# Tail of the second feed-forward block and the final normalisation: chunking of the output projection, PSUM budget for the RMS statistics, engine split and final scaling

A Trainium2 kernel in Tile, reviewed for correctness before it was run.

## The reference

~~~python
import jax, jax.numpy as jnp
from jax import lax
import numpy as np
D_MODEL = 1024
BATCH = 1
SEQ = 512
DEPTH = 2
DEC_BATCH = 8
DEC_SEQ = 16
PAST_LEN = 512
CHUNK = 64
LEFT_CHUNKS = 8
BAND_LEFT = LEFT_CHUNKS * CHUNK
BAND = BAND_LEFT + CHUNK
N_HEADS = 16
HEAD_DIM = D_MODEL // N_HEADS
CONV_WIDTH = 31
CONV_HIST = CONV_WIDTH - 1
FFN_HIDDEN = -(-8 * D_MODEL // (3 * 256)) * 256
REL_CLIP = 128
N_REL = 2 * REL_CLIP + 1
N_A_LAYERS = DEPTH // 2
N_B_LAYERS = DEPTH - N_A_LAYERS
EPS = 1e-6
NEG_INF = -1e30
kernel_name = "yoco_conformer_chunk_band_attention_stream_step"
def rms_norm(x, g):
    xf = x.astype(jnp.float32)
    y = xf * lax.rsqrt(jnp.mean(xf * xf, axis=-1, keepdims=True) + EPS)
    return (y * g.astype(jnp.float32)).astype(x.dtype)
def layer_norm(x, g, b):
    xf = x.astype(jnp.float32)
    mu = jnp.mean(xf, axis=-1, keepdims=True)
    var = jnp.mean(jnp.square(xf - mu), axis=-1, keepdims=True)
    y = (xf - mu) * lax.rsqrt(var + EPS)
    return (y * g.astype(jnp.float32) + b.astype(jnp.float32)).astype(x.dtype)
def swiglu_ffn(h, g, w_in, w_out):
    a, b = jnp.split(rms_norm(h, g) @ w_in, 2, axis=-1)
    return h + (jax.nn.silu(a) * b) @ w_out
def conv_module(h, hist, g, w_pw1, b_pw1, w_dw, b_dw, ln_g, ln_b, w_pw2, b_pw2):
    a, gate = jnp.split(rms_norm(h, g) @ w_pw1 + b_pw1, 2, axis=-1)
    glu = a * jax.nn.sigmoid(gate)
    full = jnp.concatenate([hist.astype(glu.dtype), glu], axis=1)
    y = lax.conv_general_dilated(
        full, w_dw[:, None, :].astype(full.dtype), window_strides=(1,), padding="VALID",
        dimension_numbers=("NWC", "WIO", "NWC"), feature_group_count=D_MODEL) + b_dw
    y = jax.nn.silu(layer_norm(y, ln_g, ln_b))
    return h + y @ w_pw2 + b_pw2, full[:, -CONV_HIST:]
def rel_bias_band(table, n_q, n_k, left):
    dist = jnp.arange(n_q)[:, None] + left - jnp.arange(n_k)[None, :]
    idx = jnp.clip(dist, -REL_CLIP, REL_CLIP) + REL_CLIP
    return table[:, idx].astype(jnp.float32)
def band_attention_prompt(q, k, v, table):
    B, T, H, Dh = q.shape
    nc = T // CHUNK
    scale = HEAD_DIM ** -0.5
    pad = ((0, 0), (BAND_LEFT, 0), (0, 0), (0, 0))
    kp = jnp.pad(k, pad)
    vp = jnp.pad(v, pad)
    bias = rel_bias_band(table, CHUNK, BAND, BAND_LEFT)
    q_chunks = q.reshape(B, nc, CHUNK, H, Dh).transpose(1, 0, 2, 3, 4)
    def one_chunk(args):
        c, q_blk = args
        start = c * CHUNK
        k_blk = lax.dynamic_slice_in_dim(kp, start, BAND, axis=1)
        v_blk = lax.dynamic_slice_in_dim(vp, start, BAND, axis=1)
        s = jnp.einsum("bqhd,bkhd->bhqk", q_blk, k_blk).astype(jnp.float32) * scale + bias
        valid = (start - BAND_LEFT + jnp.arange(BAND)) >= 0
        s = jnp.where(valid[None, None, None, :], s, NEG_INF)
        p = jax.nn.softmax(s, axis=-1).astype(v_blk.dtype)
        return jnp.einsum("bhqk,bkhd->bqhd", p, v_blk)
    out = lax.map(one_chunk, (jnp.arange(nc), q_chunks))
    return out.transpose(1, 0, 2, 3, 4).reshape(B, T, H * Dh)
def band_attention_sample(q, k_all, v_all, table):
    B, S, H, Dh = q.shape
    W = k_all.shape[1] - S
    scale = HEAD_DIM ** -0.5
    bias = rel_bias_band(table, S, W + S, W)
    s = jnp.einsum("bqhd,bkhd->bhqk", q, k_all).astype(jnp.float32) * scale + bias
    p = jax.nn.softmax(s, axis=-1).astype(v_all.dtype)
    return jnp.einsum("bhqk,bkhd->bqhd", p, v_all).reshape(B, S, H * Dh)
def run_trunk(x, conv_hist, past_k, past_v,
              norm_conv, w_pw1, b_pw1, w_dw, b_dw, ln_g, ln_b, w_pw2, b_pw2,
              norm_kv, w_kv, norm_attn, w_q, w_o, rel_bias,
              norm_ffn, w_ffn_in, w_ffn_out, norm_final):
    B, T, _ = x.shape
    h = x
    new_hist = []
    k = v = None
    for l in range(DEPTH):
        if l < N_A_LAYERS:
            h, st = conv_module(h, conv_hist[l], norm_conv[l], w_pw1[l], b_pw1[l], w_dw[l],
                                b_dw[l], ln_g[l], ln_b[l], w_pw2[l], b_pw2[l])
            new_hist.append(st)
        else:
            if l == N_A_LAYERS:
                k, v = jnp.split(rms_norm(h, norm_kv) @ w_kv, 2, axis=-1)
                k = k.reshape(B, T, N_HEADS, HEAD_DIM)
                v = v.reshape(B, T, N_HEADS, HEAD_DIM)
            j = l - N_A_LAYERS
            q = (rms_norm(h, norm_attn[j]) @ w_q[j]).reshape(B, T, N_HEADS, HEAD_DIM)
            if past_k is None:
                o = band_attention_prompt(q, k, v, rel_bias[j])
            else:
                o = band_attention_sample(q, jnp.concatenate([past_k.astype(k.dtype), k], axis=1),
                                          jnp.concatenate([past_v.astype(v.dtype), v], axis=1),
                                          rel_bias[j])
            h = h + o @ w_o[j]
        h = swiglu_ffn(h, norm_ffn[l], w_ffn_in[l], w_ffn_out[l])
    return rms_norm(h, norm_final), jnp.stack(new_hist, axis=0), k, v
def setup_inputs(seed: int = 0) -> dict:
    key = jax.random.key(seed)
    ks = jax.random.split(key, 32)
    D, F, HD = D_MODEL, FFN_HIDDEN, N_HEADS * HEAD_DIM
    cache_rows = min(BAND_LEFT, PAST_LEN)
    def nrm(k, shape, scale):
        return jax.random.normal(k, shape, jnp.float32) * scale
    return {
        "x_prompt": nrm(ks[0], (BATCH, SEQ, D), 1.0),
        "x_sample": nrm(ks[1], (DEC_BATCH, DEC_SEQ, D), 1.0),
        "cache_conv": nrm(ks[2], (N_A_LAYERS, DEC_BATCH, CONV_HIST, D), 0.5),
        "cache_k": nrm(ks[3], (DEC_BATCH, cache_rows, N_HEADS, HEAD_DIM), 1.0),
        "cache_v": nrm(ks[4], (DEC_BATCH, cache_rows, N_HEADS, HEAD_DIM), 1.0),
        "norm_conv": 1.0 + nrm(ks[5], (N_A_LAYERS, D), 0.01),
        "w_pw1": nrm(ks[6], (N_A_LAYERS, D, 2 * D), D ** -0.5),
        "b_pw1": nrm(ks[7], (N_A_LAYERS, 2 * D), 0.01),
        "w_dw": nrm(ks[8], (N_A_LAYERS, CONV_WIDTH, D), CONV_WIDTH ** -0.5),
        "b_dw": nrm(ks[9], (N_A_LAYERS, D), 0.01),
        "ln_g": 1.0 + nrm(ks[10], (N_A_LAYERS, D), 0.01),
        "ln_b": nrm(ks[11], (N_A_LAYERS, D), 0.01),
        "w_pw2": nrm(ks[12], (N_A_LAYERS, D, D), D ** -0.5),
        "b_pw2": nrm(ks[13], (N_A_LAYERS, D), 0.01),
        "norm_kv": 1.0 + nrm(ks[14], (D,), 0.01),
        "w_kv": nrm(ks[15], (D, 2 * HD), D ** -0.5),
        "norm_attn": 1.0 + nrm(ks[16], (N_B_LAYERS, D), 0.01),
        "w_q": nrm(ks[17], (N_B_LAYERS, D, HD), D ** -0.5),
        "w_o": nrm(ks[18], (N_B_LAYERS, HD, D), HD ** -0.5),
        "rel_bias": nrm(ks[19], (N_B_LAYERS, N_HEADS, N_REL), 0.2),
        "norm_ffn": 1.0 + nrm(ks[20], (DEPTH, D), 0.01),
        "w_ffn_in": nrm(ks[21], (DEPTH, D, 2 * F), D ** -0.5),
        "w_ffn_out": nrm(ks[22], (DEPTH, F, D), F ** -0.5),
        "norm_final": 1.0 + nrm(ks[23], (D,), 0.01),
    }
def reference(x_prompt, x_sample, cache_conv, cache_k, cache_v,
              norm_conv, w_pw1, b_pw1, w_dw, b_dw, ln_g, ln_b, w_pw2, b_pw2,
              norm_kv, w_kv, norm_attn, w_q, w_o, rel_bias,
              norm_ffn, w_ffn_in, w_ffn_out, norm_final):
    weights = (norm_conv, w_pw1, b_pw1, w_dw, b_dw, ln_g, ln_b, w_pw2, b_pw2,
               norm_kv, w_kv, norm_attn, w_q, w_o, rel_bias,
               norm_ffn, w_ffn_in, w_ffn_out, norm_final)
    B, T, _ = x_prompt.shape
    zero_hist = jnp.zeros((N_A_LAYERS, B, CONV_HIST, D_MODEL), x_prompt.dtype)
    y_prompt, conv_prompt, k_full, v_full = run_trunk(x_prompt, zero_hist, None, None, *weights)
    keep = min(BAND_LEFT, T)
    k_prompt = k_full[:, T - keep:]
    v_prompt = v_full[:, T - keep:]
    y_sample, conv_sample, k_sample, v_sample = run_trunk(x_sample, cache_conv, cache_k, cache_v, *weights)
    return (y_prompt, y_sample, conv_prompt, conv_sample, k_prompt, v_prompt, k_sample, v_sample)
_drawn_inputs = setup_inputs
def setup_inputs(seed=0):
    import zlib
    import numpy as np
    out = dict(_drawn_inputs(seed))
    spreads = {}
    factors = {'norm_conv': 5.064,
     'b_pw1': 5.259,
     'b_dw': 3.99,
     'ln_g': 7.641,
     'ln_b': 7.876,
     'b_pw2': 4.632,
     'norm_kv': 23.48,
     'norm_attn': 33.34,
     'rel_bias': 10.666,
     'norm_ffn': 6.19,
     'norm_final': 33.823,
     'cache_k': 4.098,
     'cache_v': 8.0}
    for name, (base, spread) in spreads.items():
        noise = np.random.default_rng([zlib.crc32(name.encode()), seed]).standard_normal(out[name].shape)
        drawn = base * np.exp(spread * noise) if base else spread * noise
        out[name] = __import__('jax').numpy.asarray(drawn.astype(out[name].dtype))
    for name, factor in factors.items():
        out[name] = (out[name] * factor).astype(out[name].dtype)
    return out
~~~

## The kernel before

This version passed the check below.

Parts that the change does not touch are left out, as marked.

~~~python
from contextlib import ExitStack
import concourse.bass as bass
import concourse.tile as tile
from concourse import mybir
from concourse._compat import with_exitstack
from concourse.masks import make_identity
F32 = mybir.dt.float32
F32R = mybir.dt.float32r
AF = mybir.ActivationFunctionType
ALU = mybir.AluOpType
PSUM = bass.MemoryType.PSUM
P = 128
D = 1024
KT = D // P
F = 2816
FT = F // P
H = 16
NP = H // 2
DH = 64
T = 512
NB = 8
SB = 16
HT = 320
W = 31
HIST = W - 1
SEG = HIST + SB
GSW = 16 * SEG + 4
GPW = HIST + 384 + 2
RELW = 384
NT = T + NB * SB
EPS = 1e-6
NEG = -1e30
GR = ((0, 256), (256, 384))
TG = (slice(0, 256), slice(256, 640))
TH = (slice(0, HT), slice(HT, 2 * HT))
FS = ((0, 6), (6, 6), (12, 6))
FC = ((18, 4),)
FD = ((0, 6), (6, 6), (12, 6))
F1 = ((0, 6), (6, 6), (12, 5), (17, 5))
CH = 6
NPL = 3
WE = "vpvp"
FP = (8, 4)
CM = 6
HP = 2000
LATE = (0, 1)
CUT, LCUT = 8, 7
PO = {2: 0, 4: 1, 7: 2}
PL1 = ((0, 2, 2, 2, 2, 2, 2, 2), (0, 0, 0, 3, 0, 0, 0, 2))
PL2 = (2, 2)
PFA = 3
PFB = 3
SQ = 'aaaaaaaa'
C01 = 4
NB1 = 2
SSQ = 'avavavav'
SCUT = 8
CB, QB, KB = 5, 1, 1
XPAD, WPAD, OPAD, HPAD = 0, 40, 16, 16
OG = (0, 1)
BO = "a0 s0 a1 s1 b0 b1 t0 p0 c0 t1 c1"
BL = "a0 s0 a1 s1 t0 b0 b1 c0 t1 c1 p0"
FG = (1, 0)
SSQ1 = 'ppapappp'
LNO = ((1, 5, 4, 3, 6, 0, 2, 7), (3, 5, 6, 4, 2, 7, 1, 0))
PLAN = ("a0 y a1 a2 a4 x a3 a5 a6 l04 p04 l05 d0213 a7 b0 p05 b1 l07 p07 l06 b2 q00 s0 p06 n0 b3 b4 b5 d145 l13 w0 b7 r0 p13 b6 f q16 s1 d101 d127 n1 f f w1 r1")
V_NCONV, V_BPW1, V_BDW, V_LNG, V_LNB, V_BPW2 = 0, 8, 24, 32, 40, 48
V_NKV, V_NATT, V_NFFN, V_NFIN, V_N = 56, 64, 72, 88, 96
V_DW, V_DW4, V_NDW = 0, KT * W, KT * W + KT * 32
@with_exitstack
def tile_trunk(ctx, tc, xT, vecs, hist, w_pw1, w_pw2, w_in0, w_out0, w_in1, w_out1,
               w_kq, w_v, w_o, rel, kc, vc, y_out, convp_out, convs_out, k_out, v_out):
    nc = tc.nc
    cst = ctx.enter_context(tc.tile_pool(name="cst", bufs=1))
    wp = ctx.enter_context(tc.tile_pool(name="wp", bufs=2))
    w2s = ExitStack()
    w2 = w2s.enter_context(tc.tile_pool(name="w2", bufs=2, space=PSUM))
    uid = [0]
    tps = ExitStack()
    mm = tps.enter_context(tc.tile_pool(name="mm0", bufs=4, space=PSUM))
    tp = tps.enter_context(tc.tile_pool(name="tp0", bufs=2))
    def nm(s):
        uid[0] += 1
        return f"{s}_{uid[0]}"
    def mmt(n=512):
        return mm.tile([P, n], F32, tag="mm", name=nm("mm"))
    def w2t():
        return w2.tile([P, 1024], F32, tag="w2", name=nm("w2"))
    h = cst.tile([P, KT, NT], F32, name="h", tag="h")
    def load_x(g):
        g0, n = GR[g]
        for k in range(0, KT, 4):
            nc.sync.dma_start(h[:, k:k + 4, g0:g0 + n], xT[g][:, k:k + 4, :])
    load_x(0)
    vec = cst.tile([P, V_N], F32, name="vec", tag="vec")
    nc.scalar.dma_start(vec, vecs[:, 0:V_N])
    ident = cst.tile([P, P], F32, name="ident", tag="ident")
    make_identity(nc, ident)
    onec = cst.tile([P, 1], F32, name="onec", tag="onec")
    nc.gpsimd.memset(onec, 1.0 / D)
    mhalf = cst.tile([P, 4], F32, name="mhalf", tag="mhalf")
    nc.gpsimd.memset(mhalf, -0.5)
    bca = cst.tile([P, NT], F32, name="bca", tag="bca")
    hb1 = cst.tile([P, 2 * KT], F32, name="hb1", tag="hb1")
    nc.vector.tensor_scalar(out=hb1, in0=vec[:, V_BPW1:V_BPW1 + 2 * KT], scalar1=0.5,
                            scalar2=None, op0=ALU.mult)
    def col(base, i):
        return vec[:, base + i:base + i + 1]
    def wsplit(src, k, n, parts=1, pool=0, cuts=1, gains=None):
        raw = wp.tile([P, 2048], F32, tag="raw", name=nm("raw"))
        hi = wp.tile([P, 2048], F32R, tag="whi", name=nm("whi"))
        lo = wp.tile([P, 2048], F32R, tag="wlo", name=nm("wlo"))
        sz = k * n
        if parts > 1:
            nc.sync.dma_start(raw[:, :sz].rearrange("p (m c) -> p m c", m=parts), src)
        else:
            src = src if len(src.shape) == 2 else src.rearrange("p m c -> p (m c)")
            for i in range(cuts):
                a, b = sz * i // cuts, sz * (i + 1) // cuts
                nc.sync.dma_start(raw[:, a:b], src[:, a:b])
        if gains is not None:
            for a, b, gain in gains:
                nc.scalar.activation(out=hi[:, a:b], in_=raw[:, a:b], func=AF.Copy, scale=gain)
                nc.vector.scalar_tensor_tensor(out=lo[:, a:b], in0=raw[:, a:b], scalar=gain,
                                               in1=hi[:, a:b].bitcast(F32), op0=ALU.mult,
                                               op1=ALU.subtract)
            return hi, lo
        with tc.high_priority(offset=HP):
            for i in range(cuts):
                a, b = sz * i // cuts, sz * (i + 1) // cuts
                nc.scalar.activation(out=hi[:, a:b], in_=raw[:, a:b], func=AF.Copy)
                c = b - (b - a) * pool // 4
                for eng, a, b in ((nc.vector, a, c), (nc.gpsimd, c, b)):
                    if a < b:
                        eng.tensor_tensor(out=lo[:, a:b], in0=raw[:, a:b],
                                          in1=hi[:, a:b].bitcast(F32), op=ALU.subtract)
        return hi, lo
    def xsplit(src, hi, lo):
        nc.scalar.activation(out=hi, in_=src, func=AF.Copy)
        nc.vector.tensor_tensor(out=lo, in0=src, in1=hi.bitcast(F32), op=ALU.subtract)
    def new_xs(g):
        n = GR[g][1]
        t = cst.tile([P, 2, KT, n], F32R, tag=f"x{g}", name=nm("x"))
        return t[:, 0], t[:, 1]
    def mm3(ps, wts, xs):
        last = len(wts) - 1
        for i, ((wh, wl), (xh, xl)) in enumerate(zip(wts, xs)):
            nc.tensor.matmul(ps, wh, xh, start=(i == 0), stop=False)
            nc.tensor.matmul(ps, wl, xh, start=False, stop=False)
            nc.tensor.matmul(ps, wh, xl, start=False, stop=(i == last))
    def square(s, n, eng="a"):
        q = tp.tile([P, 384], F32, tag="sq", name=nm("sq"))
        if eng == "a":
            nc.scalar.activation(out=q[:, :n], in_=s, func=AF.Square)
        else:
            e = nc.vector if eng == "v" else nc.gpsimd
            e.tensor_tensor(out=q[:, :n], in0=s, in1=s, op=ALU.mult)
        return q[:, :n]
    def colmean(st, pieces, n, cut, tag, eng=nc.gpsimd):
        nt = n // P
        srcs = []
        prev = acc = None
        for s in pieces[:cut]:
            if prev is None:
                prev = s()
                continue
            if acc is None:
                acc = tp.tile([P, 384], F32, tag="acc", name=nm("acc"))
            eng.tensor_tensor(out=acc[:, :n], in0=prev, in1=s(), op=ALU.add)
            prev = acc[:, :n]
        if prev is not None:
            srcs.append(lambda: prev)
        srcs += pieces[cut:]
        w = len(srcs)
        for k, f in enumerate(srcs):
            s = f()
            for t in range(nt):
                nc.tensor.matmul(st[:, 512 + t * w + k:513 + t * w + k], s[:, t * P:(t + 1) * P],
                                 onec, start=True, stop=True)
        r = tp.tile([P, 4], F32, tag=tag, name=nm(tag))
        if w > 1:
            nc.vector.tensor_reduce(out=r[:, :nt],
                                    in_=st[:, 512:512 + nt * w].rearrange("p (t k) -> p t k", k=w),
                                    op=ALU.add, axis=mybir.AxisListType.X)
            return r, r[:, :nt]
        return r, st[:, 512:512 + nt]
    def spread(st, r, n):
        for t in range(n // P):
            nc.tensor.matmul(st[:, t * P:(t + 1) * P], r[:, t:t + 1].to_broadcast([P, P]), ident,
                             start=True, stop=True)
        return st[:, :n]
    def rstd_bc(pieces, n, engs=SQ, cut=CUT, r2=None, eng=nc.gpsimd):
        st = w2t()
        nt = n // P
        r, v = colmean(st, [lambda s=s, e=e: square(s, n, e) for s, e in zip(pieces, engs)], n,
                       cut, "rst", eng)
        nc.vector.tensor_scalar(out=r[:, :nt], in0=v, scalar1=EPS, scalar2=None,
                                op0=ALU.add)
        if r2 is None:
            r2 = tp.tile([P, 4], F32, tag="rst2", name=nm("rst2"))
        nc.gpsimd.tensor_tensor(out=r2[:, :nt], in0=r[:, :nt], in1=mhalf[:, :nt], op=ALU.pow)
        return spread(st, r2, n), r2
    def hp(g, k):
        g0, n = GR[g]
        return h[:, k, g0:g0 + n]
    def rms(g, gain, engs=SQ, cut=CUT, eng=nc.gpsimd):
        n = GR[g][1]
        bc, _ = rstd_bc([hp(g, k) for k in range(KT)], n, engs, cut, None, eng)
        xh, xl = new_xs(g)
        for k in range(KT):
            t = tp.tile([P, 384], F32, tag="n1", name=nm("n1"), bufs=NB1)
            nc.vector.scalar_tensor_tensor(out=t[:, :n], in0=hp(g, k), scalar=col(gain, k),
                                           in1=bc, op0=ALU.mult, op1=ALU.mult)
            xsplit(t[:, :n], xh[:, k, :], xl[:, k, :])
        return xh, xl, None, None
    def rms_late(g, gain, engs=SQ, cut=CUT):
        n = GR[g][1]
        xh, xl = new_xs(g)
        for k in range(KT):
            src = hp(g, k)
            if gain is not None:
                t = tp.tile([P, 384], F32, tag="n1", name=nm("n1"), bufs=NB1)
                nc.vector.tensor_scalar(out=t[:, :n], in0=src, scalar1=col(gain, k),
                                        scalar2=None, op0=ALU.mult)
                src = t[:, :n]
            xsplit(src, xh[:, k, :], xl[:, k, :])
        rt = cst.tile([P, 4], F32, tag=f"rt{g}", name=nm("rt"))
        bc, _ = rstd_bc([hp(g, k) for k in range(KT)], n, engs, cut, rt)
        b = bca[:, GR[g][0]:GR[g][0] + n]
        nc.scalar.activation(out=b, in_=bc, func=AF.Copy)
        return xh, xl, b, rt
    R0 = rms_late if LATE[0] else rms
    R1 = rms_late if LATE[1] else rms
    def xk(x, ks):
        return [(x[0][:, k, :], x[1][:, k, :]) for k in ks]
    def ffn_in(wsrc, j, xs, hid, jj, groups, pool):
        wh, wl = wsplit(wsrc[j], 16, P, pool=pool)
        for g in groups:
            n = GR[g][1]
            ps = []
            for ab in range(2):
                pt = mmt()
                mm3(pt[:, :n], [(wh[:, (ab * 8 + k) * P:(ab * 8 + k + 1) * P],
                                 wl[:, (ab * 8 + k) * P:(ab * 8 + k + 1) * P]) for k in range(KT)],
                    xk(xs[g], range(KT)))
                ps.append(pt[:, :n])
            bc = xs[g][2]
            with tc.high_priority(offset=HP):
                s = tp.tile([P, 384], F32, tag="t1", name=nm("t1"))
                t = tp.tile([P, 384], F32, tag="t2", name=nm("t2"))
                if bc is None:
                    nc.scalar.activation(out=s[:, :n], in_=ps[0], func=AF.Silu)
                    nc.vector.tensor_tensor(out=t[:, :n], in0=s[:, :n], in1=ps[1], op=ALU.mult)
                else:
                    nc.vector.tensor_tensor(out=s[:, :n], in0=ps[0], in1=bc, op=ALU.mult)
# ... lines 256 to 258 left out
                xsplit(t[:, :n], hid[g][0][:, jj, :], hid[g][1][:, jj, :])
    def out_tile(wts, ch, b, m, g, hid):
        wh, wl = wts
        n = GR[g][1]
# ... lines 263 to 265 left out
        with tc.high_priority(offset=HP):
            nc.vector.tensor_tensor(out=hp(g, m), in0=pt[:, :n], in1=hp(g, m), op=ALU.add)
    def ffn_out(wsrc, j0, ch, hid, groups, pool):
        mg = 4 if ch <= 4 else 2 if ch <= 8 else 1
        ws = []
# ... lines 271 to 282 left out
    def ffn(pool, w_in, w_out, xs, groups, chunks, pl=0, og=None, cm=CM, pad=(0, 0)):
        for j0, ch in chunks:
            hid = {}
            for g in groups:
                n = GR[g][1]
                t = pool[g].tile([P, pad[g] + 2 * cm * n], F32, tag=f"hid{g}", name=nm("hid"))
# ... lines 289 to 294 left out
    hp0 = hid0.enter_context(tc.tile_pool(name="hp0", bufs=1))
    cv = ExitStack()
    cp = cv.enter_context(tc.tile_pool(name="cp", bufs=1))
    dr = cv.enter_context(tc.tile_pool(name="dr", bufs=2, space=bass.MemoryType.DRAM))
    dwv = cp.tile([P, V_NDW], F32, name="dwv", tag="dwv")
    def load_hist(c0, c1):
        nc.sync.dma_start(gs[:, c0:c1, 0:8, :], hist[:, c0:c1])
    def dcol(i):
        return dwv[:, i:i + 1]
    gsf = cp.tile([P, KT, GSW], F32, name="gs", tag="gs")
# ... lines 305 to 308 left out
    gp = cp.tile([P, KT, GPW], F32, name="gp", tag="gp")
    nc.gpsimd.memset(gp[:, :, HIST + 384:], 0.0)
    i4 = cst.tile([P, 32 + XPAD], F32, name="i4", tag="i4")[:, 0:32]
# ... lines 312 to 314 left out
    y0 = hp0.tile([P, 2 * CM * 256], F32, tag="hid0", name="y0")
    y = [y0[:, 0:KT * 256].rearrange("p (k n) -> p k n", k=KT),
         cp.tile([P, KT, 384], F32, name="y1", tag="y")]
# ... lines 318 to 323 left out
    def glu(c, g, wh, wl):
# ... lines 325 to 332 left out
        with tc.high_priority(offset=HP):
            t = tp.tile([P, 384], F32, tag="t1", name=nm("t1"))
            nc.scalar.activation(out=t[:, :n], in_=ps[1], func=AF.Tanh, scale=0.5,
                                 bias=hb1[:, KT + c:KT + c + 1])
            a = tp.tile([P, 384], F32, tag="t2", name=nm("t2"))
# ... lines 338 to 351 left out
    def conv_pool(c, g):
        n = GR[g][1]
        for j in range(W):
# ... lines 355 to 365 left out
            pr = tp.tile([P, 384], F32, tag="cvt", name=nm("cvt"), bufs=2)
# ... lines 367 to 393 left out
    def conv_pe_load(c, g):
        w4 = cp.tile([P, 32, 32], F32, tag="w4", name=nm("w4"))
# ... lines 396 to 402 left out
        sc = dr.tile([P, GSW], F32, tag="sc", name=nm("sc"))
        nc.sync.dma_start(sc[:, 0:full], src[:, c, :])
        x4 = cp.tile([P, 4, GSW], F32, tag="x4", name=nm("x4"))
# ... lines 406 to 423 left out
    def conv_ln(g):
# ... lines 425 to 436 left out
        for c in range(KT):
            yc = y[g][:, c, :]
            nc.vector.tensor_tensor(out=yc, in0=yc, in1=bc, op=ALU.mult)
            s = tp.tile([P, 384], F32, tag="n1", name=nm("n1"), bufs=NB1)
# ... lines 441 to 502 left out
    hp1 = hid1.enter_context(tc.tile_pool(name="hp1", bufs=1))
# ... lines 504 to 513 left out
    am = aps.enter_context(tc.tile_pool(name="am", bufs=2, space=PSUM))
    mm = aps.enter_context(tc.tile_pool(name="mm1", bufs=2, space=PSUM))
    def amt():
        return am.tile([P, 512], F32, tag="am", name=nm("am"))
    ap = at.enter_context(tc.tile_pool(name="ap", bufs=1))
    sps = ExitStack()
    sp = sps.enter_context(tc.tile_pool(name="sp", bufs=2))
    qbd = []
    for i in range(2):
        q = ap.tile([P, NB, 2, SB], F32, name=f"qbd{i}", tag=f"qbd{i}")
        nc.gpsimd.memset(q, 0.0)
        qbd.append(q)
    t256 = cst.tile([P, H], F32, name="t256", tag="t256")
    L = P * RELW
    nc.sync.dma_start(t256, bass.AP(tensor=rel.tensor, offset=rel.offset, ap=[[0, P], [L, H]]))
    BP = ap.tile([P, 2, 512], F32, name="BP", tag="BP")
    nc.gpsimd.memset(BP[:, :, 0:256], 0.0)
    BS = ap.tile([P, 576], F32, name="BS", tag="BS")
    nc.gpsimd.memset(BS[:, 0:384], 0.0)
    nc.gpsimd.memset(BS[:, 512:576], NEG)
    ts_ = cst.tile([P, NP + WPAD], F32, name="t256s", tag="t256s")[:, 0:NP]
# ... lines 535 to 540 left out
    def bias_load(p):
# ... lines 542 to 550 left out
        bt = ap.tile([P, 160 + OPAD], F32, tag="bt", name=nm("bt"), bufs=1)
# ... lines 552 to 565 left out
    GKQ = [((2 * k + t) * P, (2 * k + t + 1) * P, col(base, k))
           for t, base in enumerate((V_NKV, V_NATT)) for k in range(KT)]
    GV = [(k * 256, (k + 1) * 256, col(V_NKV, k)) for k in range(KT)]
    SOFF = {3: 0, 2: 512, 0: 896, 1: 1024}
    POFF = (0, 512, 1024, 896)
    def softmax_rows(S, mx, sm, tiles):
        k = len(tiles)
        nb = ap.tile([P, 4], F32, tag="nb", name=nm("nb"), bufs=3)
# ... lines 574 to 578 left out
        rs = ap.tile([P, 4], F32, tag="rs", name=nm("rs"), bufs=3)
# ... lines 580 to 585 left out
    def proj_kq(p):
        wh, wl = wsplit(w_kq[p], 16, P, gains=GKQ)
        kt = ap.tile([P, NT], F32, tag="kt", name=nm("kt"), bufs=2)
        qt = ap.tile([P, NT], F32, tag="qt", name=nm("qt"), bufs=QB)
# ... lines 590 to 606 left out
    def proj_v(r):
        wh, wl = wsplit(w_v[r], 8, 256, gains=GV)
        VT = ap.tile([P, 5, 256], F32, tag="vt", name=nm("vt"), bufs=2)
# ... lines 610 to 640 left out
    ORD = (3, 2, 0, 1)
    def head_a(p, hh):
        kt, qt = kts[p], qts[p]
        r = slice(hh * DH, hh * DH + DH)
        S = sp.tile([P, 1280], F32, tag="S", name=nm("S"))
        mx = ap.tile([P, 4], F32, tag="mx", name=nm("mx"), bufs=3)
        sm = ap.tile([P, 4], F32, tag="sm", name=nm("sm"), bufs=3)
# ... lines 648 to 650 left out
        KK = ap.tile([P, OPAD + 512], F32R, tag="KK", name=nm("KK"), bufs=KB)[:, OPAD:]
        KL = ap.tile([P, 512], F32R, tag="KL", name=nm("KL"), bufs=KB)
        QQ = ap.tile([P, 512], F32R, tag="QQ", name=nm("QQ"), bufs=KB)
# ... lines 654 to 681 left out
    def head_b(S):
        PT = sp.tile([P, 1280], F32, tag="PT", name=nm("PT"))
# ... lines 684 to 698 left out
    def pair_c(p, PTs):
        VT = vts[p // 2]
# ... lines 701 to 709 left out
    def samp_a(p, u, st):
        qb, kt = qbd[p % 2], kts[p]
        cache = []
        for src in (kc[p, u], vc[p, u].rearrange("p b k d -> p b (k d)")):
            for i in range(2):
                t = ap.tile([P, 2, 512], F32, tag="cache", name=nm("cache"), bufs=CB)
                nc.sync.dma_start(t, src[:, 2 * i:2 * i + 2, :])
                cache.append(t)
        KC, VC = cache[:2], cache[2:]
# ... lines 719 to 725 left out
        S = ap.tile([P, 576], F32, tag="Ss", name=nm("Ss"), bufs=2)
        mx = ap.tile([P, 4], F32, tag="mx", name=nm("mx"), bufs=3)
        sm = ap.tile([P, 4], F32, tag="sm", name=nm("sm"), bufs=3)
# ... lines 729 to 731 left out
    def samp_b(u, S):
# ... lines 733 to 736 left out
        tn = amt()
        nc.tensor.transpose(tn[0:v0 + 64, 0:P], S[:, 512 - v0:576], ident)
        PT = ap.tile([P, 640], F32, tag="PTs", name=nm("PTs"), bufs=1)
        nc.scalar.activation(out=PT[:, 0:512], in_=tr, func=AF.Copy)
        nc.vector.tensor_copy(PT[v0:v0 + 64, 512:640], tn[v0:v0 + 64, 0:P])
        return PT
    def samp_c(p, u, PT, rs, VC):
        v0 = 64 * u
        VT = vts[p // 2]
        pv = amt()
        for k in range(5):
            for b in range(4):
                if k < 4:
                    nc.tensor.matmul(pv[32 * b:32 * b + 32, 0:P],
                                     PT[:, k * P + 32 * b:k * P + 32 * b + 32],
                                     VC[b // 2][:, b % 2, k * P:(k + 1) * P], start=(k == 0), stop=False)
                else:
                    nc.tensor.matmul(pv[32 * b:32 * b + 32, 0:P],
                                     PT[v0:v0 + 64, 512 + 32 * b:512 + 32 * b + 32],
                                     VT[v0:v0 + 64, 0, (p % 2) * P:(p % 2) * P + P],
                                     start=False, stop=True)
        os_ = ap.tile([P, P], F32, tag="os", name=nm("os"), bufs=1)
        nc.vector.tensor_scalar(out=os_, in0=pv[:, 0:P], scalar1=rs[:, 0:1], scalar2=None,
                                op0=ALU.mult)
        tr = amt()
        nc.tensor.transpose(tr[:, 0:P], os_, ident)
        trv = tr[:, 0:P].rearrange("p (b h q) -> p b h q", b=4, h=2)
        for hh in range(2):
            r = slice(hh * DH, hh * DH + DH)
# ... lines 766 to 769 left out
    for p in range(NP):
        bias_load(p)
        if p < NP - 1:
            oT[p] = (ap.tile([P, NT], F32R, tag="ohi", name=nm("ohi"), bufs=3),
                     ap.tile([P, NT], F32R, tag="olo", name=nm("olo"), bufs=3))
        else:
            oT[p] = (ap.tile([P, NT], F32, tag="kt", name=nm("ohi"), bufs=2).bitcast(F32R),
                     ap.tile([P, NT], F32, tag="qt", name=nm("olo"), bufs=QB).bitcast(F32R))
        ha, sa, pt, ps = {}, {}, {}, {}
        for op in (BL if p == NP - 1 else BO).split():
            i = int(op[1])
            if op[0] == "a":
# ... lines 782 to 788 left out
            elif op[0] == "c":
                samp_c(p, i, ps[i], *sa[i][1:])
            else:
                pair_c(p, (pt[0], pt[1]))
        if p + 1 < NP:
            run(proj_kq(p + 1))
        if p % 2 == 1 and p + 1 < NP:
            run(proj_v(p // 2 + 1))
        if p in PO:
            proj_o(PO[p])
    sps.close()
    aps.close()
    w2s.close()
    hf = ExitStack()
    tr = dict(reuse_waits="tile")
    w2 = hf.enter_context(tc.tile_pool(name="w2f", bufs=1, space=PSUM, **tr))
    mms = ExitStack()
    hf.push(mms)
    mm = mms.enter_context(tc.tile_pool(name="mm2", bufs=2, space=PSUM, **tr))
    tp = hf.enter_context(tc.tile_pool(name="tp1", bufs=2, side="right", **tr))
    tp.tile([P, 8], F32, tag="pad", name="pad1", bufs=1)
    xgs = ExitStack()
    xgp = xgs.enter_context(tc.tile_pool(name="xgp", bufs=1, side="right", **tr))
    xg = xgp.tile([P, KT, NT], F32, tag="xg", name="xg")
    xg = [xg[:, 0:4], xg[:, 4:8]]
    ENG = {"v": nc.vector, "p": nc.gpsimd}
    B11, B21, B22, T1, T2, T3, T4 = range(7)
    banks = [0]
    def bank(tag=None):
# ... lines 818 to 820 left out
        return mm.tile([P, 512], F32, tag=tag, name=nm(tag))
    proj_o(NP // 2 - 1)
    at.close()
    hpf = hf.enter_context(tc.tile_pool(name="hpf1", bufs=1, **tr))
    xp = hf.enter_context(tc.tile_pool(name="xp", bufs=1, **tr))
    def tmp(t):
        return tp.tile([P, 384], F32, tag=t, name=nm(t))[:, 0:HT]
    def add(e, out, a, b, op=ALU.add):
        ENG[e].tensor_tensor(out=out, in0=a, in1=b, op=op)
    def copy(out, src):
        nc.scalar.activation(out=out, in_=src, func=AF.Copy)
    x0 = cst.tile([P, 2 * KT * 256], F32R, tag="x0", name="x0f")
    x1 = cst.tile([P, 2 * KT * 384], F32R, tag="x1", name="x1f")
    hpf.tile([P, 48], F32, tag="pad", name="pad")
    def new_hid():
        t = hpf.tile([P, 2 * CH * NT], F32R, tag="hc", name=nm("hc"))
        return t.rearrange("p (s k n) -> p s k n", s=2, k=CH)
    hids = [new_hid()]
    xe = xp.tile([P, 5 * 4 * HT], F32R, tag="xe", name="xe")
    xf = xp.tile([P, 2 * 4 * HT], F32R, tag="xf", name="xf")
    tq = xp.tile([P, 4, HT], F32, tag="tq", name="tq")
# ... lines 842 to 845 left out
    xc = [(xb[2 * i], xb[2 * i + 1]) for i in range(7)]
    blk = [[xg[q][:, :, c] for c in TH] for q in range(2)]
    raw_slot = [[xc[B11], xc[T4]], [xc[B21], xc[B22]]]
    def gate(a, b, hid, jj, c):
        s, t = tmp("t1"), tmp("t2")
        add("v", s, a, bca[:, c], ALU.mult)
        nc.scalar.activation(out=s, in_=s, func=AF.Silu)
        add("v", t, b, bca[:, c], ALU.mult)
        add("v", t, s, t, ALU.mult)
        xsplit(t, hid[:, 0, jj, c], hid[:, 1, jj, c])
    def plain(j, jj, q, wts):
        wh, wl = wts
        c = TH[q]
        ps = []
        for ab in range(2):
            pt = bank()
            o = [(8 * ab + (k + 4 * ab) % 8) * P for k in range(KT)]
            mm3(pt[:, :HT], [(wh[:, i:i + P], wl[:, i:i + P]) for i in o],
                [(raw_slot[k // 4][q][0][:, k % 4, :], raw_slot[k // 4][q][1][:, k % 4, :])
                 for k in range(KT)])
            ps.append(pt[:, :HT])
        with tc.high_priority(offset=HP):
            gate(ps[0], ps[1], hids[0], jj, c)
    def prod(ps, w, x, first):
        wh, wl = w
        xh, xl = x
        for k in range(4):
            c = slice(k * P, (k + 1) * P)
            for i, (a, b) in enumerate(((wh, xh), (wl, xh), (wh, xl))):
                nc.tensor.matmul(ps, a[:, c], b[:, k, :], start=(first and k == 0 and i == 0),
                                 stop=(k == 3 and i == 2), skip_group_check=not first)
    def quarter(hi, lo, i):
        return hi[:, 512 * i:512 * i + 512], lo[:, 512 * i:512 * i + 512]
    class Unit:
        def __init__(u, j, hid, jj):
            u.j, u.hid, u.jj = j, hid, jj
        def prep(u, a22=None):
            r = wp.tile([P, 2048], F32, tag="raw", name=nm("raw"))
            nc.sync.dma_start(r, w_in1[u.j])
            hi = wp.tile([P, 2048], F32R, tag="whi", name=nm("whi"))
            lo = wp.tile([P, 2048], F32R, tag="wlo", name=nm("wlo"))
            if a22 is None:
                bk = wf.tile([P, 2 * 1536], F32R, tag="bk", name=nm("bk"))
                a22 = bk[:, 0:512], bk[:, 1536:2048]
            else:
                bk = None
            q = u.q = [r[:, 512 * i:512 * i + 512] for i in range(4)]
            u.r = r[:, 0:1024]
            with tc.high_priority(offset=HP):
                xsplit(r[:, 0:1024], hi[:, 0:1024], lo[:, 0:1024])
                xsplit(q[2], *a22)
                add(WE[0], q[0], q[0], q[3], ALU.subtract)
                add(WE[1], q[3], q[3], q[2])
                add(WE[2], q[2], q[2], q[0], ALU.subtract)
                xsplit(r[:, 1024:2048], hi[:, 1024:2048], lo[:, 1024:2048])
                add(WE[3], q[1], q[1], q[2], ALU.subtract)
            u.a11, u.a12, u.s2, u.s1 = [quarter(hi, lo, i) for i in range(4)]
            u.a22 = a22
            if bk is not None:
                u.prep_back(bk)
        def prep_back(u, bk=None):
            if bk is None:
                bk = wf.tile([P, 2 * 1536], F32R, tag="bk", name=nm("bk"))
            bh, bl = bk[:, 512:1536], bk[:, 2048:3072]
            with tc.high_priority(offset=HP):
                xsplit(u.r, bh, bl)
            u.s3, u.s4 = [quarter(bh, bl, i) for i in range(2)]
        def m1(u):
            u.pa = bank("pa")[:, 0:HT]
            u.u = tmp("acc")
            prod(u.pa, u.a11, xc[B11], True)
            with tc.high_priority(offset=2 * HP):
                copy(u.u, u.pa)
        def m5(u):
            u.pc = bank("pc")[:, 0:HT]
            u.v = tmp("sq")
            prod(u.pc, u.s1, xc[T1], True)
            with tc.high_priority(offset=2 * HP):
                copy(u.v, u.pc)
        def m6(u):
            u.pb = bank("pb")[:, 0:HT]
            prod(u.pb, u.s2, xc[T2], True)
            with tc.high_priority(offset=2 * HP):
                add("v", u.pb, u.pb, u.u)
                add("v", u.pc, u.pb, u.v)
        def m2(u):
            prod(u.pa, u.a12, xc[B21], False)
            with tc.high_priority(offset=2 * HP):
                u.s = tmp("t1")
                nc.scalar.activation(out=u.s, in_=u.pa, func=AF.Silu)
        def m7(u):
            prod(u.pb, u.s3, xc[T3], False)
            with tc.high_priority(offset=2 * HP):
                u.c = tmp("acc")
                add("v", u.c, u.pb, u.v)
        def m3(u):
            prod(u.pc, u.s4, xc[B22], False)
            with tc.high_priority(offset=HP):
                s = tmp("t3")
                nc.scalar.activation(out=s, in_=u.pc, func=AF.Silu)
                add("v", s, s, u.c, ALU.mult)
                xsplit(s, u.hid[:, 0, u.jj, TH[1]], u.hid[:, 1, u.jj, TH[1]])
        def m4(u):
            prod(u.pb, u.a22, xc[T4], False)
            with tc.high_priority(offset=HP):
                t = tmp("t2")
                add("v", t, u.s, u.pb, ALU.mult)
                xsplit(t, u.hid[:, 0, u.jj, TH[0]], u.hid[:, 1, u.jj, TH[0]])
    def outs(c):
        j0, ch = F1[c]
        hid = hids[c]
        for m0 in range(0, KT, 2):
            src = w_out1[m0:m0 + 2, :, j0 * P:(j0 + ch) * P].rearrange("m p c -> p m c")
            wh, wl = wsplit(src, ch * 2, P, parts=2)
            for m in range(m0, m0 + 2):
                b = (m - m0) * ch
                for t in (TH[1], TH[0]) if m == 0 else (TG[1], TG[0]):
                    n = t.stop - t.start
                    pt = bank()
                    mm3(pt[:, :n], [(wh[:, (b + k) * P:(b + k + 1) * P],
                                     wl[:, (b + k) * P:(b + k + 1) * P]) for k in range(ch)],
                        [(hid[:, 0, k, t], hid[:, 1, k, t]) for k in range(ch)])
                    with tc.high_priority(offset=HP):
                        nc.vector.tensor_tensor(out=h[:, m, t], in0=pt[:, :n], in1=h[:, m, t],
                                                op=ALU.add)
    for q in range(2):
        for k in range(KT):
            x = xg[k // 4][:, k % 4, TH[q]]
            nc.scalar.activation(out=x, in_=h[:, k, TH[q]], func=AF.Copy,
                                 scale=col(V_NFFN + KT, k))
            if k % 2:
                hi, lo = raw_slot[k // 4][q]
                k0 = k % 4 - 1
                xsplit(blk[k // 4][q][:, k0:k0 + 2, :], hi[:, k0:k0 + 2, :], lo[:, k0:k0 + 2, :])
    for g in range(2):
        g0, n = GR[g]
        bc, _ = rstd_bc([hp(g, k) for k in range(KT)], n, SQ, CUT)
        nc.scalar.activation(out=bca[:, g0:g0 + n], in_=bc, func=AF.Copy)
    def bcast(c):
        return bca[:, c].unsqueeze(1).to_broadcast([P, 4, HT])
    def put(i, src):
        xsplit(src, *xc[i])
    (b11, b12), (b21, b22) = blk
    for j in range(NPL):
        wts = wsplit(w_in1[j], 16, P)
        for q in range(2):
            plain(j, j, q, wts)
            if j == NPL - 1 and q == 0:
                with tc.high_priority(offset=HP):
                    put(B11, b11)
                    put(B21, b21)
        if j == 0:
            for x, c in ((b12, 1), (b11, 0), (b22, 1), (b21, 0)):
                add("v", x, x, bcast(TH[c]), ALU.mult)
            add("v", tq, b12, b11, ALU.subtract)
            put(T1, tq)
            add("v", tq, b22, tq, ALU.subtract)
            put(T2, tq)
            add("v", b12, b22, b12, ALU.subtract)
            put(T3, b12)
            add("v", tq, b21, tq, ALU.subtract)
    u = Unit(NPL, hids[0], NPL)
    u.prep((hids[0][:, 0, CH - 1, 0:512], hids[0][:, 1, CH - 1, 0:512]))
    with tc.high_priority(offset=HP):
        put(B22, b22)
        put(T4, tq)
    where = {}
    for c, (j0, ch) in enumerate(F1):
        for jj in range(ch):
            where[j0 + jj] = c, jj
    xgs.close()
    wf = hf.enter_context(tc.tile_pool(name="wf", bufs=2, side="right", **tr))
    u.prep_back()
    for f in (u.m1, u.m5, u.m6, u.m2):
        f()
    for j in range(NPL, FT):
        c, jj = where[j]
        w = None
        if j + 1 < FT:
            w = Unit(j + 1, hids[c], where[j + 1][1])
            w.prep()
        if w:
# ... lines 1028 to 1033 left out
        if w:
            w.m6()
            w.m2()
        if jj == F1[c][1] - 1:
            outs(c)
            if w:
                hids.append(new_hid())
                w.hid = hids[-1]
        u = w
    mms.close()
    w2 = hf.enter_context(tc.tile_pool(name="w2g", bufs=2, space=PSUM, **tr))
    bcs = {}
    with tc.high_priority(offset=HP):
        for g in (1, 0):
            bcs[g], _ = rstd_bc([hp(g, k) for k in range(KT)], GR[g][1], SQ, KT, None, nc.vector)
            if g == 1:
                b1 = bca[:, 256:640]
                nc.scalar.activation(out=b1, in_=bcs[1], func=AF.Copy)
    for g in (1, 0):
        g0, n = GR[g]
        for k in range(KT):
            if k < FP[g]:
                nc.vector.scalar_tensor_tensor(out=hp(g, k), in0=hp(g, k), scalar=col(V_NFIN, k),
                                               in1=bcs[g], op0=ALU.mult, op1=ALU.mult)
            else:
                nc.scalar.activation(out=hp(g, k), in_=hp(g, k), func=AF.Copy,
                                     scale=col(V_NFIN, k))
                nc.gpsimd.tensor_tensor(out=hp(g, k), in0=hp(g, k), in1=b1, op=ALU.mult)
            if k % 2:
                nc.sync.dma_start(y_out[:, k - 1:k + 1, g0:g0 + n], h[:, k - 1:k + 1, g0:g0 + n])
    hf.close()
def kernel(**inputs):
    import numpy as np
    import concourse.bacc as bacc
    from concourse.bass_utils import run_bass_kernel_spmd
    a = {k: np.asarray(v) for k, v in inputs.items()}
    def feat(x):
        return x.T.reshape(KT, P, -1).transpose(1, 0, 2)
    def mtiles(w, k):
# ... lines 1073 to 1091 left out
    for l in range(2):
        t = mtiles(a["w_ffn_in"][l], KT)
        b = t[FT:]
        if l:
            b = b.reshape(FT, P, 2, 4 * P)[:, :, ::-1]
        ffn.append(np.stack([t[:FT].reshape(FT, P, -1), b.reshape(FT, P, -1)],
                            axis=2).reshape(FT, P, 2048))
        ffn.append(mtiles(a["w_ffn_out"][l], FT).reshape(KT, P, FT * P))
    wk = mtiles(a["w_kv"][:, :D], KT)
    wq = mtiles(a["w_q"][0], KT)
# ... lines 1102 to 1108 left out
    ins = {"xa": xT[:, :, :256], "xb": xT[:, :, 256:], "vecs": vecs, "hist": hist,
           "w_pw1": w_pw1, "w_pw2": w_pw2, "w_in0": ffn[0], "w_out0": ffn[1], "w_in1": ffn[2],
           "w_out1": ffn[3], "w_kq": w_kq, "w_v": w_v, "w_o": w_o, "rel": rel, "ck": ck, "cv": cv}
    ins = {k: np.ascontiguousarray(v) for k, v in ins.items()}
    outs = {"y": (P, KT, NT), "convp": (P, KT, HIST), "convs": (P, KT, NB, SEG),
# ... lines 1114 to 1116 left out
    ai = {k: nc.dram_tensor("in_" + k, v.shape, mybir.dt.from_np(v.dtype),
                            kind="ExternalInput").ap() for k, v in ins.items()}
    ao = {k: nc.dram_tensor("out_" + k, s, F32, kind="ExternalOutput").ap()
          for k, s in outs.items()}
    with tile.TileContext(nc, schedule_with_timeline_sim=True) as tc:
        tile_trunk(tc, (ai["xa"], ai["xb"]), ai["vecs"], ai["hist"], ai["w_pw1"], ai["w_pw2"],
                   ai["w_in0"], ai["w_out0"], ai["w_in1"], ai["w_out1"], ai["w_kq"], ai["w_v"],
                   ai["w_o"], ai["rel"], ai["ck"], ai["cv"], ao["y"], ao["convp"], ao["convs"],
                   ao["k"], ao["v"])
# ... lines 1126 to 1141 left out
~~~

## The change

The change splits the last FFN into chunks of 6, 6, 6 and 4. The last chunk's output projection loads all its weights in two groups of four tiles and finishes the 384-token group for every row tile before the 256-token group. The RMS statistics tile shrinks from two PSUM banks to one by placing the column sums at offset 384, so two such tiles fit beside the six matmul banks and no PSUM pool has to be closed and reopened before the final norm. The final scaling becomes a ScalarE gain followed by one VectorE multiply per pair of row tiles, and two subtractions of the block-product setup move to GpSimd.

~~~diff
--- before.py
+++ after.py
@@ -35,13 +35,12 @@
 TH = (slice(0, HT), slice(HT, 2 * HT))
 FS = ((0, 6), (6, 6), (12, 6))
 FC = ((18, 4),)
 FD = ((0, 6), (6, 6), (12, 6))
-F1 = ((0, 6), (6, 6), (12, 5), (17, 5))
+F1 = ((0, 6), (6, 6), (12, 6), (18, 4))
 CH = 6
 NPL = 3
 WE = "vpvp"
-FP = (8, 4)
 CM = 6
 HP = 2000
 LATE = (0, 1)
 CUT, LCUT = 8, 7
@@ -83,10 +82,11 @@
         uid[0] += 1
         return f"{s}_{uid[0]}"
     def mmt(n=512):
         return mm.tile([P, n], F32, tag="mm", name=nm("mm"))
+    sums = [512]
     def w2t():
-        return w2.tile([P, 1024], F32, tag="w2", name=nm("w2"))
+        return w2.tile([P, 1024 if sums[0] == 512 else 512], F32, tag="w2", name=nm("w2"))
     h = cst.tile([P, KT, NT], F32, name="h", tag="h")
     def load_x(g):
         g0, n = GR[g]
         for k in range(0, KT, 4):
@@ -170,21 +170,21 @@
             prev = acc[:, :n]
         if prev is not None:
             srcs.append(lambda: prev)
         srcs += pieces[cut:]
-        w = len(srcs)
+        w, c0 = len(srcs), sums[0]
         for k, f in enumerate(srcs):
             s = f()
             for t in range(nt):
-                nc.tensor.matmul(st[:, 512 + t * w + k:513 + t * w + k], s[:, t * P:(t + 1) * P],
+                nc.tensor.matmul(st[:, c0 + t * w + k:c0 + 1 + t * w + k], s[:, t * P:(t + 1) * P],
                                  onec, start=True, stop=True)
         r = tp.tile([P, 4], F32, tag=tag, name=nm(tag))
         if w > 1:
             nc.vector.tensor_reduce(out=r[:, :nt],
-                                    in_=st[:, 512:512 + nt * w].rearrange("p (t k) -> p t k", k=w),
+                                    in_=st[:, c0:c0 + nt * w].rearrange("p (t k) -> p t k", k=w),
                                     op=ALU.add, axis=mybir.AxisListType.X)
             return r, r[:, :nt]
-        return r, st[:, 512:512 + nt]
+        return r, st[:, c0:c0 + nt]
     def spread(st, r, n):
         for t in range(n // P):
             nc.tensor.matmul(st[:, t * P:(t + 1) * P], r[:, t:t + 1].to_broadcast([P, P]), ident,
                              start=True, stop=True)
@@ -800,12 +800,11 @@
     aps.close()
     w2s.close()
     hf = ExitStack()
     tr = dict(reuse_waits="tile")
-    w2 = hf.enter_context(tc.tile_pool(name="w2f", bufs=1, space=PSUM, **tr))
-    mms = ExitStack()
-    hf.push(mms)
-    mm = mms.enter_context(tc.tile_pool(name="mm2", bufs=2, space=PSUM, **tr))
+    w2 = hf.enter_context(tc.tile_pool(name="w2f", bufs=2, space=PSUM, **tr))
+    sums[0] = 384
+    mm = hf.enter_context(tc.tile_pool(name="mm2", bufs=2, space=PSUM, **tr))
     tp = hf.enter_context(tc.tile_pool(name="tp1", bufs=2, side="right", **tr))
     tp.tile([P, 8], F32, tag="pad", name="pad1", bufs=1)
     xgs = ExitStack()
     xgp = xgs.enter_context(tc.tile_pool(name="xgp", bufs=1, side="right", **tr))
@@ -950,25 +949,32 @@
             with tc.high_priority(offset=HP):
                 t = tmp("t2")
                 add("v", t, u.s, u.pb, ALU.mult)
                 xsplit(t, u.hid[:, 0, u.jj, TH[0]], u.hid[:, 1, u.jj, TH[0]])
+    def out_tile1(c, wts, b, m, t):
+        wh, wl = wts
+        n, ch, hid = t.stop - t.start, F1[c][1], hids[c]
+        pt = bank()
+        mm3(pt[:, :n], [(wh[:, (b + k) * P:(b + k + 1) * P], wl[:, (b + k) * P:(b + k + 1) * P])
+                        for k in range(ch)], [(hid[:, 0, k, t], hid[:, 1, k, t])
+                                              for k in range(ch)])
+        with tc.high_priority(offset=HP):
+            nc.vector.tensor_tensor(out=h[:, m, t], in0=pt[:, :n], in1=h[:, m, t], op=ALU.add)
     def outs(c):
         j0, ch = F1[c]
-        hid = hids[c]
-        for m0 in range(0, KT, 2):
-            src = w_out1[m0:m0 + 2, :, j0 * P:(j0 + ch) * P].rearrange("m p c -> p m c")
-            wh, wl = wsplit(src, ch * 2, P, parts=2)
-            for m in range(m0, m0 + 2):
-                b = (m - m0) * ch
-                for t in (TH[1], TH[0]) if m == 0 else (TG[1], TG[0]):
-                    n = t.stop - t.start
-                    pt = bank()
-                    mm3(pt[:, :n], [(wh[:, (b + k) * P:(b + k + 1) * P],
-                                     wl[:, (b + k) * P:(b + k + 1) * P]) for k in range(ch)],
-                        [(hid[:, 0, k, t], hid[:, 1, k, t]) for k in range(ch)])
-                    with tc.high_priority(offset=HP):
-                        nc.vector.tensor_tensor(out=h[:, m, t], in0=pt[:, :n], in1=h[:, m, t],
-                                                op=ALU.add)
+        mg = 4 if c == len(F1) - 1 else 2
+        ws = []
+        for m0 in range(0, KT, mg):
+            src = w_out1[m0:m0 + mg, :, j0 * P:(j0 + ch) * P].rearrange("m p c -> p m c")
+            ws.append(wsplit(src, ch * mg, P, parts=mg))
+            if mg == 2:
+                for m in range(m0, m0 + mg):
+                    for t in (TH[1], TH[0]) if m == 0 else (TG[1], TG[0]):
+                        out_tile1(c, ws[-1], (m - m0) * ch, m, t)
+        if mg == 4:
+            for t in (TG[1], TG[0]):
+                for m in range(KT):
+                    out_tile1(c, ws[m // mg], (m % mg) * ch, m, t)
     for q in range(2):
         for k in range(KT):
             x = xg[k // 4][:, k % 4, TH[q]]
             nc.scalar.activation(out=x, in_=h[:, k, TH[q]], func=AF.Copy,
@@ -1000,11 +1006,11 @@
             add("v", tq, b12, b11, ALU.subtract)
             put(T1, tq)
             add("v", tq, b22, tq, ALU.subtract)
             put(T2, tq)
-            add("v", b12, b22, b12, ALU.subtract)
+            add("p", b12, b22, b12, ALU.subtract)
             put(T3, b12)
-            add("v", tq, b21, tq, ALU.subtract)
+            add("p", tq, b21, tq, ALU.subtract)
     u = Unit(NPL, hids[0], NPL)
     u.prep((hids[0][:, 0, CH - 1, 0:512], hids[0][:, 1, CH - 1, 0:512]))
     with tc.high_priority(offset=HP):
         put(B22, b22)
@@ -1039,29 +1045,19 @@
             if w:
                 hids.append(new_hid())
                 w.hid = hids[-1]
         u = w
-    mms.close()
-    w2 = hf.enter_context(tc.tile_pool(name="w2g", bufs=2, space=PSUM, **tr))
-    bcs = {}
-    with tc.high_priority(offset=HP):
-        for g in (1, 0):
-            bcs[g], _ = rstd_bc([hp(g, k) for k in range(KT)], GR[g][1], SQ, KT, None, nc.vector)
-            if g == 1:
-                b1 = bca[:, 256:640]
-                nc.scalar.activation(out=b1, in_=bcs[1], func=AF.Copy)
     for g in (1, 0):
         g0, n = GR[g]
+        with tc.high_priority(offset=HP):
+            bc, _ = rstd_bc([hp(g, k) for k in range(KT)], n, SQ, KT, None, nc.vector)
         for k in range(KT):
-            if k < FP[g]:
-                nc.vector.scalar_tensor_tensor(out=hp(g, k), in0=hp(g, k), scalar=col(V_NFIN, k),
-                                               in1=bcs[g], op0=ALU.mult, op1=ALU.mult)
-            else:
-                nc.scalar.activation(out=hp(g, k), in_=hp(g, k), func=AF.Copy,
-                                     scale=col(V_NFIN, k))
-                nc.gpsimd.tensor_tensor(out=hp(g, k), in0=hp(g, k), in1=b1, op=ALU.mult)
-            if k % 2:
-                nc.sync.dma_start(y_out[:, k - 1:k + 1, g0:g0 + n], h[:, k - 1:k + 1, g0:g0 + n])
+            nc.scalar.activation(out=hp(g, k), in_=hp(g, k), func=AF.Copy, scale=col(V_NFIN, k))
+        for k in range(0, KT, 2):
+            hv = h[:, k:k + 2, g0:g0 + n]
+            nc.vector.tensor_tensor(out=hv, in0=hv, in1=bc.unsqueeze(1).to_broadcast([P, 2, n]),
+                                    op=ALU.mult)
+            nc.sync.dma_start(y_out[:, k:k + 2, g0:g0 + n], hv)
     hf.close()
 def kernel(**inputs):
     import numpy as np
     import concourse.bacc as bacc
~~~

## The check

The check is the build for the chip, then a run in the instruction-level simulator with its race detector on. The run must end, and the outputs must be finite and agree with the reference within bounds. The ways it can end:

A. it passes
B. a data race: two accesses to the same memory (SBUF, PSUM or DRAM) that nothing orders, a PSUM bank conflict among them
C. a semaphore race: a wait that different increments can meet, or an increment or clear that is not ordered with a wait and can change what the wait sees
D. deadlock or hang: instructions wait on each other for ever, whether the build finds the cycle, the simulator stops, or the run times out
E. NaN or inf turns up in an output or on the way
F. wrong values: finite, but they differ from the reference by more than the check allows
G. a read of memory that was never written or still holds another tile's data, or an access out of bounds
H. the build refuses the kernel: no space, an operand or instruction that the hardware rules do not allow, or a check of the builder such as low-precision accumulation
I. the chip stops the program with an error

## The review, before the run

**PSUM budget.** `mm2` serves tags `pa`, `pb` and `pc` with `bufs=2`, which is six banks. `w2f` was one tile of 1024 fp32 (two banks) and is now two tiles of 512 fp32 (one bank each). The total stays at eight. Removing `mms` and `w2g` leaves a plain LIFO stack in `hf`.

**Statistics tile.** `sums[0] = 384` is set when `w2f` opens, so earlier callers still see 512 and 1024. `spread` writes `st[:, :n]` with n at most 384. Both remaining callers cut at 8 of 8 pieces, so `w` is 1 and the sums occupy columns 384 to 386. Even w = 8 would end at 408.

Sums and broadcast now share a bank. The order is sum matmuls, the VectorE `tensor_scalar` on `v`, the GpSimd pow, the `spread` matmuls, then the readers of `bc`. Each step consumes the previous one, so PE and VectorE never meet in the bank. Every matmul here has `start=True, stop=True`. As the Trainium skill's PSUM page states, a starting matmul clears the written bits of the bank but not its data, so the earlier columns survive. The old version already issued two or three such matmuls per bank.

**Final scaling.** The squares read `hp(g, k)` before ScalarE scales it in place, and Tile tracks that WAR. VectorE then multiplies `hv` by `bc.unsqueeze(1).to_broadcast([P, 2, n])`: one PSUM input, one SBUF input, output identical to `in0`. The DMA of the same `hv` waits on that multiply. Groups 0:256 and 256:640 are disjoint and pairs 0, 2, 4, 6 cover all eight tiles. The value (h·gain)·rstd matches the reference up to rounding. The two `w2` tiles use separate banks, and the earlier users were released at the copies into `bca`.

**Output projection.** For ch = 6, `mg` is 2 and 12·128 = 1536 columns fit in `raw`. For ch = 4, `mg` is 4 and 16·128 = 2048 fit exactly. `ws` then holds two splits, against two slots each of `raw`, `whi` and `wlo`, and no later split follows. The last unit's `whi` and `wlo` quarters are finished by `m2`; its `m7`, `m3` and `m4` use `bk`. No cycle over slots appears. The indices `ws[m // mg]` and `(m % mg) * ch` match the `m p c -> p m c` layout.

**Chunk table.** The sizes sum to 22 and none exceeds `CH` = 6. `where` and `outs` both derive from `F1`. Chunk 0 is unchanged, so the borrowed row `hids[0][:, 0, CH - 1, 0:512]` keeps its lifetime. `hc` has one slot. The next chunk's tile is first written by the following unit's `m3` or `m4`, after `w.hid = hids[-1]`, and waits for every `outs(c)` read. During `outs(c)` the next unit holds one `pb` and one `pc`, which leaves a slot in each for the rotating `bank()`.

**GpSimd subtractions.** `b12`, `b22`, `b21` and `tq` are all fp32 SBUF tiles, so no PSUM operand reaches GpSimd. Program order is preserved: `b12` is read by `tq = b12 - b11` before it is overwritten, and `put(T2, tq)` reads `tq` before its last update. These are dependencies on tracked tiles. The `wf` pool that reuses the space of `xg` has to wait for GpSimd too, and the tile release depends on all accessors.

**Least trust.** `proj_o(NP // 2 - 1)` runs after `w2t` has shrunk, and its body is not shown. If it took a `w2t()` tile and sliced beyond column 512, the build would fail or the access would leave the tile. It cannot use tag `mm` there, since that would need ten banks. `bank` is defined just before the call, which points to the six rotating banks. A hidden use of the deleted `FP` is possible but unlikely, because its visible meaning is only the final split.

Chances: A 88%, B 2%, C 0.5%, D 2%, E 0.5%, F 2%, G 2%, H 2.5%, I 0.5%.

Forecast: A

## The result

The version passed the check. It also gave the right result on a Trainium2 chip.

## Which parts matter

Each of these was run through the same check:

- the change without its part at lines 39 to 39 (from `F1 = ((0, 6), (6, 6), (12, 5), (17, 5))`) of the kernel before: was refused by the build ("IndexError: slice (None, Some(2560), None) for dimension 1 is out of range [0, 2048] for [128, 2048] /   line 1118, in kernel: tile_trunk(tc, (ai["xa"], ai["xb"]), ai["vecs"], ai["hist"], ai["w_pw1"], ai["w_pw2"], /   line 1044, in tile_trunk: outs(c)")
- the change without its part at lines 804 to 970 (from `w2 = hf.enter_context(tc.tile_pool(name="w2f", bufs=1, space=PSUM, **t`) of the kernel before: passed the check

## Why

The full version passed the check and gave the right result on a Trainium2 chip. Two further runs show which parts depend on one another.

**The new output projection needs the new chunk table.** `mg = 4 if c == len(F1) - 1 else 2` makes the last chunk load four row tiles per split. With `(18, 4)` that is 16·128 = 2048 columns, exactly the width of `raw`, `whi` and `wlo`. With the old last entry `(17, 5)` it is 20·128 = 2560. That run was refused by the build, with the slice 2560 out of range for `[128, 2048]`, reached through `outs(c)`.

The last chunk keeps both splits in `ws` through both token groups, and each weight tag has `bufs=2`. Two live splits fill the two slots, and no later split follows. Keeping the group-outer order with `mg = 2` would have needed four live splits against two slots (not run).

**Statistics in one bank.** `sums[0] = 384` narrows `w2t` to 512 fp32, one 2 KiB bank. `spread` writes at most columns 0 to 383. With a cut of 8 the sums take at most columns 384 to 386. Two such tiles and six banks in `mm2` make eight.

Inside the bank each step consumes the one before: sum matmuls, the VectorE `tensor_scalar`, the GpSimd power, the `spread` matmuls, then the readers of `bc`. Each matmul is a complete group. As the Trainium skill's page on PSUM states, a starting matmul clears written bits, not data, so sums already written in the bank survive. Leaving `sums` at 512 while raising `w2f` to `bufs=2` would have asked for ten banks (not run).

**The second slot is not needed for correctness.** The run that kept the old lines 804 to 970 left `w2f` at one two-bank slot and kept the old `outs`, while `w2g` was gone. It passed. There, group 1's tile comes first in code and its last reader is group 1's last multiply. Group 0's first sum matmul comes later in code and waits for that release. Nothing in group 1 needs group 0's tile, so no cycle forms. That run also shows that the new final norm does not depend on the new projection order.

**Final scaling.** `rstd_bc` reads `hp(g, k)` for the squares before the in-place `nc.scalar.activation` applies the gain, and Tile orders the write after those reads. Scaling first would have put the gain into the mean square and given wrong values (not run). The multiply has one PSUM input, `bc`, and one SBUF input, `hv`. The output DMA reads that same `hv`, so it waits for the multiply.

**GpSimd subtractions.** All operands are SBUF tiles. `tq` reads `b12` before `add("p", b12, b22, b12, ALU.subtract)` overwrites it, and `put(T2, tq)` reads `tq` before its last update. Tile tracks these orders across engines.

**Not settled.** The GpSimd move and the new final scaling were never taken out on their own. The body of `proj_o` and all but the last line of `bank` are left out above, so their safety under the narrower `w2t` rests on the passing run. No timing is shown, so nothing here says whether the change is faster.

## On a chip

The result states that this version also gave the right result on a Trainium2 chip, so correctness there rests on a run. Speed stays open, including whether the two subtractions moved to GpSimd wait on VectorE for the shared SBUF ports. The Trainium skill's page on SBUF describes that contention as blocking, and no timing was shown.

## The review in hindsight

The forecast was right. The deciding steps were the counts: six banks for `mm2` plus two single-bank statistics tiles, and `mg` times `ch` times 128 columns against the 2048 of `raw`. The review found that four row tiles of a chunk with `ch` = 4 "fit exactly". The run with the old `F1` confirmed how tight that is, since `ch` = 5 asks for 2560 and the build refuses.

The review treated the chunk table and the output projection in separate paragraphs. It did not say outright that the new `outs` cannot live with the old table. One more multiplication, 4·5·128, would have shown it. This does not touch the verdict.

The place it trusted least, `proj_o(NP // 2 - 1)` after the shrink of `w2t`, was a fair choice because its body is left out above. The passing run closes it.

## What to carry to other kernels

When a loop regroups its weight loads, multiply the group size by every entry of the chunk table that can reach it and by the columns per tile, and compare with the fixed tile width. Here 2048 fits exactly and 2560 is refused by the build. When statistics and their broadcast are packed into one PSUM bank, check that the column ranges fit the tile, that no accumulation group in the bank is still open when another matmul starts one, and that an enforced dependency separates any two accesses by different engines to the same bank and quadrant, reads included. A second slot may only buy overlap: with a single slot, check that the holder's last reader comes before the waiter in code and does not need the waiter's tile.
